# A change to a kernel

A Trainium2 kernel in raw Bass. Each change is traced through the code before it is run; then its result is given, and at the end why.

## The inputs

From the reference program:

~~~python
D_MODEL = 1024
BATCH = 1
SEQ = 128
DEPTH = 2
DEC_BATCH = 1
DEC_SEQ = 256
PAST_LEN = 128
GRID_W = 64
N_MOD = 6
EPS = 1e-6
POOL_WIDTH = 256
POOL_GROUPS = 4
POOL_GROUP_CH = POOL_WIDTH // POOL_GROUPS
POOL_WINDOWS = (2, 4, 8, 16)
SSD_WIDTH = 256
SSD_HEAD_DIM = 64
SSD_HEADS = SSD_WIDTH // SSD_HEAD_DIM
SSD_GROUPS = 2
SSD_STATE = 128
SSD_CONV = 5
SSD_CHUNK = 128
SSD_CONV_CH = SSD_WIDTH + 2 * SSD_GROUPS * SSD_STATE
ATT_HEADS = 4
ATT_HEAD_DIM = 64
ATT_QK = 2 * ATT_HEAD_DIM
ATT_V = 2 * ATT_HEAD_DIM
ATT_WIDTH = ATT_HEADS * ATT_V
Q_BLOCK = 128
ROPE_THETA = 10000.0
MIX_WIDTH = POOL_WIDTH + SSD_WIDTH + ATT_WIDTH
IN_COLS = POOL_WIDTH + SSD_WIDTH + SSD_CONV_CH + 2 * SSD_HEADS + 2 * ATT_HEADS * ATT_QK + ATT_HEADS * ATT_V
PEER_HEADS = 8
PEER_KEYS = 128
PEER_EXPERTS = PEER_KEYS * PEER_KEYS
PEER_TOPK = 16
PEER_QDIM = 256
PEER_HALF = PEER_QDIM // 2
PEER_BLOCK = 128
kernel_name = "hybrid_pool_ssd_diffattn_peer_dit_step"
~~~

The reference program's inputs, by name, type and shape:

~~~text
x_prompt: float32 [1, 128, 1024]
x_sample: float32 [1, 256, 1024]
cache_attn_k: float32 [1, 2, 128, 4, 128]
cache_attn_v: float32 [1, 2, 128, 4, 128]
state_ssd_fwd: float32 [1, 2, 4, 64, 128]
state_ssd_bwd: float32 [1, 2, 4, 64, 128]
c: float32 [1, 1024]
c_ctx: float32 [1024]
mod_w: float32 [2, 1024, 6144]
mod_b: float32 [2, 6144]
norm1_w: float32 [2, 1024]
norm2_w: float32 [2, 1024]
w_in: float32 [2, 1024, 2824]
pool_w: float32 [2, 4, 64, 64]
pool_scale: float32 [2, 256]
ssd_conv_w: float32 [2, 768, 5]
ssd_conv_b: float32 [2, 768]
ssd_A_log: float32 [2, 2, 4]
ssd_dt_bias: float32 [2, 2, 4]
ssd_D: float32 [2, 2, 4]
ssd_norm_w: float32 [2, 256]
attn_lambda: float32 [2, 4, 64]
attn_subln_w: float32 [2, 128]
w_out: float32 [2, 1024, 1024]
peer_wq: float32 [2, 1024, 2048]
peer_keys: float32 [2, 2, 8, 128, 128]
peer_u: float32 [2, 16384, 1024]
peer_v: float32 [2, 16384, 1024]
final_norm_w: float32 [1024]
~~~

## The kernel

This version passes the check below. Parts that the changes do not touch are left out, as marked.

~~~python
from contextlib import ExitStack
import numpy as np
import concourse.bass as bass
from concourse import mybir
ALU = mybir.AluOpType
ACT = mybir.ActivationFunctionType
F32 = mybir.dt.float32
U32 = mybir.dt.uint32
AX_X = mybir.AxisListType.X
P = 128
D = 1024
DB = D // P
DEPTH = 2
EPS = 1e-6
POOL_WINDOWS = (2, 4, 8, 16)
GRID_W = 64
SSD_HEADS = 4
CONV_BLOCKS = 6
TAPS = 5
ATT_HEADS = 4
ATT_SCALE = 64 ** -0.5
PEER_HEADS = 8
TOPK = 16
EXPERTS = 128 * 128
PICKS = PEER_HEADS * TOPK
CHUNK = 512
BANKS = 4
RING = 10
UNIT = 4
LOT = 64
SHARE = 16
QUAD = 32
LAG = 19
GAP = 3
CELLS = ((0, 1, 16), (1, 1, 8), (2, 2, 5), (4, 4, 3), (8, 8, 1))
PACKED = sum(rows * columns for _, rows, columns in CELLS)
NEG = -1e30
RANK = 1024.0
LOWEST = -3.0e38
STEPS = 2 * DEPTH
W_SLOTS = 2
W_PLACES = 3
MOD_ORDER = (2, 3, 0, 1, 4, 5, 8, 9, 6, 7, 10, 11)
MOD_SCALES = (2, 3, 8, 9)
MOD_FIRST, MOD_LAST = (2, 4, 10), (1, 7, 11)
MOD_AT = {"summed": (4,), "states": (5,), "scanned": (8,), ("head", 0): (9,), ("head", 1): (6,), ("head", 2): (7,),
          "late": (10, 11)}
def rows_at(j):
    before = [] if j in MOD_FIRST else [MOD_ORDER[MOD_ORDER.index(j) - 1]]
    return before + ([j] if j in MOD_LAST else [])
W_IN = {"pz": (0, 512), "xb0": (512, 512), "xb1": (1024, 264), "q": (1288, 512), "k": (1800, 512), "v": (2312, 512)}
def shape_constants():
    j, i = np.arange(P)[:, None], np.arange(P)[None, :]
    parts = {
# ... lines 55 to 58 left out
        "iota": np.tile(RANK * np.arange(TOPK, dtype=np.float32), (P, 1)),
# ... lines 60 to 72 left out
    parts["lam"] = np.tile(np.array([lam_init + [1.0 - x for x in lam_init]]), (P, 1))
# ... lines 74 to 88 left out
    def __init__(self, sems, known):
        self.sems, self.known, self.reached, self.total = sems, known, {}, {}
    def mark(self, name, *key, n=1):
        self.total[name] = self.total.get(name, 0) + n
        self.reached[name, *key] = self.total[name]
        return self.sems[name], n
    def after(self, name, *key):
        if not self.known:
            return self.sems[name], 1
        return self.sems[name], self.known[name, *key]
EVENTS = """indexed consts_in x_in cond_in cond_ready par_in par_ready bias_in
# ... lines 100 to 103 left out
def build_pass(nc, io, where, known):
    jobs, events = known or ({}, {})
    stack = ExitStack()
    with stack:
        def sb(name, cols, dt=F32, rows=P):
            return stack.enter_context(nc.sbuf_tensor(name, [rows, cols], dt))
        sems = {n: stack.enter_context(nc.semaphore(n)) for n in EVENTS}
        for n in range(BANKS):
            sems["psum_full", n] = stack.enter_context(nc.semaphore(f"psum_full{n}"))
            sems["psum_taken", n] = stack.enter_context(nc.semaphore(f"psum_taken{n}"))
        w_landed = [stack.enter_context(nc.semaphore(f"w_landed{n}")) for n in range(W_PLACES)]
        row_landed = [stack.enter_context(nc.semaphore(f"row_landed{n}")) for n in range(RING + W_SLOTS * DB * CHUNK // D + 33)]
        u_used = stack.enter_context(nc.semaphore("u_used"))
        v_used = stack.enter_context(nc.semaphore("v_used"))
        M = Marks(sems, events)
        mark, after = M.mark, M.after
# ... lines 120 to 129 left out
        mod_rows = sb("mod_rows", CHUNK)
# ... lines 131 to 140 left out
        psum = [stack.enter_context(nc.psum_tensor(f"psum{n}", [P, CHUNK], F32)) for n in range(BANKS)]
        acc = [stack.enter_context(nc.psum_tensor(f"acc{n}", [P, CHUNK], F32)) for n in range(2)]
        h_kept = stack.enter_context(nc.psum_tensor("h_kept", [P, D], F32))
        def c(name, a=0, n=None):
            at, size = where[name]
            return const[:, at + a:at + (size if n is None else a + n)]
# ... lines 147 to 149 left out
        def region(at, n):
            return work[:, at:at + n]
        class Layout:
            pass
        def blocks_of(at, b, n):
            return region(at, b * n).rearrange("p (b n) -> p b n", b=b)
        def latent_layout():
            L = Layout()
# ... lines 158 to 191 left out
        def context_layout(early):
            L = Layout()
# ... lines 194 to 247 left out
        def of_layer(layer):
            return slice(QUAD * layer, QUAD * layer + 24)
        def dots_at(k, t):
            return (sum(st.T for st in steps[:k]) + t) % 2 * PICKS
        vw_places = [held[:, :] for held in vw] + [region(16384 + i * CHUNK, CHUNK) for i in range(2)]
        def vw_of(k, t, q):
            return vw_places[q % (4 if k == STEPS - 1 else 2)]
        def job(pe, *key):
            n = len(numbers)
            numbers[key] = n
            if n >= BANKS:
                pe.wait_ge(sems["psum_taken", n % BANKS], n // BANKS)
            return psum[n % BANKS]
        def number(key):
            return jobs.get(key, 0)
        def bank(*key):
            return psum[number(key) % BANKS]
        def made(*key):
            n = numbers.get(key, number(key))
            return sems["psum_full", n % BANKS], 1
        def full(*key):
            return sems["psum_full", number(key) % BANKS], number(key) // BANKS + 1
        def take(*key):
            took.append(key)
            return sems["psum_taken", number(key) % BANKS], 1
        def taken(*key):
            return sems["psum_taken", number(key) % BANKS], number(key) // BANKS + 1
        class Step:
            def __init__(self, k):
                self.k, self.layer, self.s = k, k // 2, 1 - k % 2
                self.first = k % 2 == 0
                self.lat = self.s == 0
                self.T = 2 - self.s
                self.X = 2 * self.s
                self.N = P * self.T
                self.NK = self.N + (P if self.lat else 0)
                self.early = k == 1
                self.L = layouts[k]
        steps = [Step(k) for k in range(STEPS)]
        chunks = []
        for st in steps:
            k, last = st.k, st.T - 1
            if st.first:
                chunks += [(("mod", st.layer, j), ("mod", st.layer, j)) for j in MOD_ORDER[:4]]
            if not st.early:
                chunks += [(("q", k), ("q", k, last)), (("k", k), ("k", k, last))]
            chunks += [(("v", k), ("v", k, last)),
                       (("xb1", k), ("xb", k, 5)), (("xb0", k), ("xb", k, 3)), (("pz", k), ("pz", k, last))]
            if st.first:
                chunks += [(("mod", st.layer, j), ("mod", st.layer, j)) for j in MOD_ORDER[4:10]]
            chunks += [(("wo", k, cc), ("wo", k, last, cc)) for cc in range(2)]
            chunks += [(("wq", k, cc), ("pq", k, 4 * cc + 3)) for cc in range(4)]
            if k + 1 < STEPS and steps[k + 1].early:
                chunks += [((name, k + 1), (name, k + 1, steps[k + 1].T - 1)) for name in "qk"]
            if st.first:
                chunks += [(("mod", st.layer, j), ("mod", st.layer, j)) for j in MOD_ORDER[10:]]
        chunk_no = {key: n for n, (key, _) in enumerate(chunks)}
        w_places = [held[:, :] for held in wring] + [region(10288, DB * CHUNK)]
# ... lines 306 to 313 left out
        def chunk_line(*key):
            return w_places[w_place[chunk_no[key]]][:, 0:DB * W_IN.get(key[0], (0, CHUNK))[1]]
        def chunk(*key):
            return chunk_line(*key).rearrange("p (b n) -> p b n", b=DB)
        def chunk_landed(*key):
            n = chunk_no[key]
            return w_landed[w_place[n]], 16 * w_filled[n]
        plans = gather_plans(steps)
        stream, after_step = [], {}
        for k, plan in enumerate(plans):
            for name, events in plan.items():
                if name is None:
                    after_step[k] = len(stream)
                stream += [(kind, ek, t, r) for kind, ek, t, i in events if kind in "uv"
                           for r in range(i * UNIT, (i + 1) * UNIT)]
        first_v = next(key for key in stream if key[0] == "v")
        row_no = {key: n for n, key in enumerate(stream)}
        slots = [held[:, :] for held in rows]
        extra = []
        def spare(views, first, last):
            extra.append((range(len(slots), len(slots) + len(views)), first, last))
            slots.extend(views)
        beside_context = [region(10288 + i * D, D) for i in range(7)]
        spare(beside_context, after_step[STEPS - 3], row_no["u", STEPS - 2, 0, 0])
        left_free = [region(i * D, D) for i in range(10)]
        spare(left_free, after_step[STEPS - 2], row_no["u", STEPS - 2, 0, 0])
        spare([wring[i][:, j * D:(j + 1) * D] for i in range(W_SLOTS) for j in range(DB * CHUNK // D)],
              row_no["u", STEPS - 1, 0, 0], len(stream))
        spare([region(i * D, D) for i in range(16)], after_step[STEPS - 1], len(stream))
        slot_of, held_before, filled, last_in = [], {}, {}, {}
        for n in range(len(stream)):
            free = list(range(RING)) + [i for which, first, last in extra if first <= n < last for i in which]
            slot = min(free, key=lambda i: last_in.get(i, -1))
            slot_of.append(slot)
            held_before[n] = last_in.get(slot)
            last_in[slot] = n
            filled[n] = filled.get(held_before[n], 0) + 1
        left_by = {after_step[STEPS - 3]: ("picked", STEPS - 3, 1),
                   after_step[STEPS - 2]: ("picked", STEPS - 2, 0),
                   after_step[STEPS - 1]: ("picked", STEPS - 1, 1)}
        counts = {"u": 0, "v": 0}
        used_after = {}
        for key in stream:
            counts[key[0]] += 1
            used_after[key] = counts[key[0]]
        def row(*key):
            n = row_no[key]
            return slots[slot_of[n]], row_landed[slot_of[n]], 16 * filled[n]
        block = stack.enter_context(nc.Block())
        @block.sync
        def _(sp):
            def load(dst, src, name, *key):
                sp.dma_start(dst, src).then_inc(*mark(name, *key, n=16))
            def load_chunk(*key):
                n = chunk_no[key]
                if w_before[n] is not None:
                    sp.wait_ge(*full(*chunks[w_before[n]][1]))
                kind = key[0]
                if kind == "mod":
                    src, at, width = io["mod_w"][key[1]], key[2] * CHUNK, CHUNK
                elif kind in ("wo", "wq"):
                    src, at, width = io["w_out" if kind == "wo" else "peer_wq"][key[1] // 2], key[2] * CHUNK, CHUNK
                else:
                    src, (at, width) = io["w_in"][key[1] // 2], W_IN[kind]
                sp.dma_start(chunk_line(*key), src[:, DB * at:DB * (at + width)]).then_inc(w_landed[w_place[n]], 16)
            def load_params(layer):
                if layer:
                    last = steps[2 * layer - 1]
                    sp.wait_ge(*taken("pm", last.k, 1))
                    sp.wait_ge(*taken("oT", last.k, last.T - 1))
                load(par[:, 0:456], io["params"][layer], "par_in", layer)
            def modulation(layer, order):
                for j in order:
                    load_chunk("mod", layer, j)
# ... lines 388 to 395 left out
            for st in steps:
# ... lines 397 to 431 left out
                else:
                    sp.wait_ge(*taken("v", k, 0))
                    sp.dma_start(io["new_v"][0, layer].rearrange("n h d -> n (h d)"), st.L.v_nat[0])\
                      .then_inc(*mark("newv", layer, n=16))
                    modulation(layer, MOD_ORDER[4:10])
                load_chunk("wo", k, 0)
# ... lines 438 to 456 left out
            for st in steps[-2:]:
# ... lines 458 to 463 left out
                for t in range(st.T):
                    sp.wait_ge(*after("y_ready", st.k, t))
                    dst = io["y_sample"][0, t * P:(t + 1) * P, :] if st.lat else io["y_prompt"][0]
                    sp.dma_start(dst, x[st.X + t][:, :]).then_inc(*mark("y_out", st.k, t, n=16))
            sp.wait_ge(*after("y_out", STEPS - 1, steps[-1].T - 1))
            sp.wait_ge(*after("newk", DEPTH - 1))
            sp.wait_ge(*after("newv", DEPTH - 1))
            sp.wait_ge(*after("states_out", DEPTH - 1))
        @block.gpsimd
        def _(pool):
            for n, (kind, k, t, r) in enumerate(stream):
                col = (steps[k].X + t) * PICKS
                if kind == "u" and r == 0:
                    pool.wait_ge(*after("indexed", k, t))
                if kind == "v" and r == 0:
                    pool.wait_ge(*after("picked", k, t))
                if n in left_by:
                    pool.wait_ge(*after(*left_by[n]))
                if held_before[n] is not None:
                    before = stream[held_before[n]]
                    pool.wait_ge(u_used if before[0] == "u" else v_used, used_after[before])
                table, at = (io["peer_u"], idx) if kind == "u" else (io["peer_v"], vidx)
                nc.gpsimd.indirect_dma_start(
                    slots[slot_of[n]], None, table,
                    bass.IndirectOffsetOnAxis(ap=at[:, col + r:col + r + 1], axis=0))\
                    .then_inc(row_landed[slot_of[n]], 16)
        @block.tensor
        def _(pe):
            mm, tr = nc.tensor.matmul, nc.tensor.transpose
            def modulation(layer, order):
                if layer == 0 and order[0] == MOD_ORDER[0]:
                    pe.wait_ge(*after("consts_in"))
                    pe.wait_ge(*after("cond_ready"))
                for j in order:
                    p = job(pe, "mod", layer, j)
                    pe.wait_ge(*chunk_landed("mod", layer, j))
                    w = chunk("mod", layer, j)
                    for b in range(DB):
                        g = b % 4 * QUAD
                        ins = mm(p[g:g + QUAD, :], cond3[:, b, :], w[:, b, :], start=(b < 4), stop=(b >= 4))
                    ins.then_inc(*made("mod", layer, j))
                    for done in rows_at(j):
                        add_groups(layer, done)
                    yield ("mod", j)
            def add_groups(layer, j):
                p = job(pe, "modr", layer, j)
                pe.wait_ge(*taken("mod", layer, j))
                mm(p[of_layer(layer), :], c("rows_of", 22 - 2 * j, 24), mod_part, start=True, stop=True)\
                    .then_inc(*made("modr", layer, j))
            def widen(st, vec, name):
                for half in range(2):
                    p = job(pe, name, st.k, vec, half)
                    at = QUAD * st.layer + 2 * (2 * vec + half) + st.s
                    mm(p[:, :], ident[of_layer(st.layer), at:at + 1].broadcast_to([24, P]), mod_rows[of_layer(st.layer), :],
                       start=True, stop=True).then_inc(*made(name, st.k, vec, half))
            def widen_first(st):
                pe.wait_ge(*after("mod_whole", st.layer, 0))
                widen(st, 1, "mod_a")
                widen(st, 0, "mod_b")
            def widen_second(st):
                pe.wait_ge(*after("mod_whole", st.layer, 1))
                widen(st, 2, "mod_g1")
                widen(st, 4, "mod_a")
                widen(st, 3, "mod_b")
            def modulate_at(st, point):
                if st.first:
                    for _ in modulation(st.layer, MOD_AT[point]):
                        pass
            def turn_h(st, which, only=None):
                name = ("hT1", "hT2")[which]
                for t in range(st.T) if only is None else (only,):
                    pe.wait_ge(*after(("h1", "h2")[which], st.k, t))
                    for half in range(2):
                        p = job(pe, name, st.k, t, half)
                        for i in range(4):
                            b = 4 * half + i
                            ins = tr(p[:, i * P:(i + 1) * P], hn[st.X + t][:, b * P:(b + 1) * P], ident)
                        ins.then_inc(*made(name, st.k, t, half))
            def project(st, name, n, slot=0, key=None):
                k = st.k
                key = key or (name, k)
                pe.wait_ge(*chunk_landed(*key))
                w = chunk(*key)
                for t in range(st.T):
                    jk = (name, k, t)
                    p = job(pe, *jk)
                    for b in range(DB):
                        ins = mm(p[:, 0:n], st.L.hT[0][:, b, t * P:(t + 1) * P], w[:, b, slot:slot + n],
                                 start=(b == 0), stop=(b == DB - 1))
                    ins.then_inc(*made(*jk))
            def conv_project(st, blocks, key):
                pe.wait_ge(*chunk_landed(*key))
                w = chunk(*key)
                for i, bb in enumerate(blocks):
                    p = job(pe, "xb", st.k, bb)
                    for b in range(DB):
                        ins = mm(p[:, 0:st.N], w[:, b, i * P:(i + 1) * P], st.L.hT[0][:, b, 0:st.N],
                                 start=(b == 0), stop=(b == DB - 1))
                    ins.then_inc(*made("xb", st.k, bb))
            def opening(st):
                k, T = st.k, st.T
                yield "start"
                widen_first(st)
                yield "h"
                turn_h(st, 0)
                pe.wait_ge(*taken("hT1", k, T - 1, 1))
                project(st, "q", CHUNK)
                yield ("in", 0)
                project(st, "k", CHUNK)
                yield ("in", 1)
            def dense(st):
                k, T, N = st.k, st.T, st.N
                project(st, "v", CHUNK)
                yield ("in", 2)
                yield "rope"
                project(st, "dt", 8, slot=256, key=("xb1", k))
                conv_project(st, range(4, 6), ("xb1", k))
                yield ("in", 3)
                conv_project(st, range(4), ("xb0", k))
                yield ("in", 4)
                yield "dt"
                project(st, "pz", CHUNK)
                yield ("in", 5)
                p = job(pe, "cum", k)
# ... lines 588 to 685 left out
                def scores_of(t, h):
                    for m in range(2):
                        p = job(pe, "s", k, t, h, m)
                        mm(p[:, 0:st.NK], st.L.qT[64 * m:64 * m + 64, h, t * P:(t + 1) * P], st.L.kT[64 * m:64 * m + 64, h, 0:st.NK],
                           start=True, stop=True).then_inc(*made("s", k, t, h, m))
# ... lines 691 to 759 left out
                modulate_at(st, "late")
            def gather(kind, k, t, i):
                if kind == "s" and t == 0 and i == PICKS // SHARE - 1:
                    pe.wait_ge(*taken("modr", steps[k].layer, MOD_ORDER[-1]))
                    widen(steps[k], 5, "mod_g2")
                if kind != "v":
                    return
                if i == 0 and ("v", k, t, 0) != first_v:
                    pe.wait_ge(*after("acc_free", *previous_tile(steps, k, t)))
                r = i * UNIT
# ... lines 770 to 773 left out
                for _, landed, count in four:
                    pe.wait_ge(landed, count)
                for half in range(2):
                    for j in range(4):
                        at = (r + j) % SHARE * QUAD
                        ins = mm(acc[half][QUAD * j:QUAD * (j + 1), :], w[:, at:at + QUAD],
                                 four[j][0][:, half * CHUNK:(half + 1) * CHUNK], start=(r == 0), stop=(r + 4 == PICKS))
                        if half:
                            ins.then_inc(v_used, 1)
            run_beside(steps, plans, lambda layer: modulation(layer, MOD_ORDER[:4]), opening, dense, gather)
        @block.scalar
        def _(act):
            A = nc.scalar.activation
            def take_rows(layer, j):
                n = MOD_ORDER.index(j)
                if n or layer:
                    act.wait_ge(*full("modr", *((layer, MOD_ORDER[n - 1]) if n else (layer - 1, MOD_ORDER[-1]))))
                if layer and not n:
                    act.wait_ge(*after("picked", 2 * layer - 1, steps[2 * layer - 1].T - 1))
                act.wait_ge(*full("mod", layer, j))
                A(mod_part, bank("mod", layer, j)[:, :], ACT.Copy).then_inc(*take("mod", layer, j))
            def widen(st, vec, name, dst):
                for half in range(2):
                    act.wait_ge(*full(name, st.k, vec, half))
                    ins = A(dst[:, half * CHUNK:(half + 1) * CHUNK], bank(name, st.k, vec, half)[:, :], ACT.Copy)
                    ins.then_inc(*take(name, st.k, vec, half))
            def widen_first(st):
                if st.k:
                    act.wait_ge(*after("h2", st.k - 1, steps[st.k - 1].T - 1))
                widen(st, 1, "mod_a", mod_a)
                widen(st, 0, "mod_b", mod_b)
            def widen_second(st):
                if st.k:
                    act.wait_ge(*after("x_mid", st.k - 1, steps[st.k - 1].T - 1))
                widen(st, 2, "mod_g1", mod_g1)
                act.wait_ge(*after("h1", st.k, st.T - 1))
                widen(st, 4, "mod_a", mod_a)
                widen(st, 3, "mod_b", mod_b)
            def modulation(layer):
                for j in MOD_ORDER[:4]:
                    take_rows(layer, j)
                    yield ("mod", j)
            def modulate_at(st, point):
                if st.first:
                    for j in MOD_AT[point]:
                        take_rows(st.layer, j)
            def carry(dst, src, *key, scale=1.0):
                act.wait_ge(*full(*key))
                A(dst, src, ACT.Copy, scale=scale).then_inc(*take(*key))
            def square(st, which, only=None):
                for t in range(st.T) if only is None else (only,):
                    if which == 0:
                        if st.k == 0:
                            act.wait_ge(*after("x_in", 2))
                        elif st.k == 1:
                            act.wait_ge(*after("x_in", 1))
                        else:
                            act.wait_ge(*after("x_new", st.k - 2, t))
                    else:
                        act.wait_ge(*after("x_mid", st.k, t))
                    A(hn[st.X + t][:, :], x[st.X + t][:, :], ACT.Square, accum_out=ss[:, t:t + 1])\
                        .then_inc(*mark("ss", st.k, which, t))
            def turn_h(st, which, only=None):
                name = ("hT1", "hT2")[which]
                for t in range(st.T) if only is None else (only,):
                    for half in range(2):
                        carry(st.L.hT[which][:, 4 * half:4 * half + 4, t * P:(t + 1) * P],
                              bank(name, st.k, t, half)[:, :].rearrange("p (b n) -> p b n", b=4), name, st.k, t, half)
            def opening(st):
                k, T = st.k, st.T
                square(st, 0)
                yield "start"
                widen_first(st)
                yield "h"
                turn_h(st, 0)
                if k and st.lat:
                    act.wait_ge(*after("newv", st.layer))
                for name, where_to in (("q", 0), ("k", 512)):
                    for t in range(T):
                        carry(st.L.qk[t][:, where_to:where_to + 512], bank(name, k, t)[:, :], name, k, t)
                    yield ("in", where_to // 512)
            def dense(st):
                k, T, N = st.k, st.T, st.N
                for t in range(T):
                    carry(st.L.v_nat[t], bank("v", k, t)[:, :], "v", k, t)
                yield ("in", 2)
                yield "rope"
                for t in range(T):
                    carry(dtraw[:, 8 * t:8 * t + 8], bank("dt", k, t)[:, 0:8], "dt", k, t)
                for b in (4, 5):
                    carry(st.L.xraw[:, b, 2:2 + N], bank("xb", k, b)[:, 0:N], "xb", k, b)
                yield ("in", 3)
                for b in range(4):
                    carry(st.L.xraw[:, b, 2:2 + N], bank("xb", k, b)[:, 0:N], "xb", k, b)
                yield ("in", 4)
                if st.first:
# ... lines 870 to 926 left out
                def exps(i):
                    t, h = heads[i]
                    act.wait_ge(*after("mx", k, t, h))
                    for m in range(2):
                        A(st.L.prob[i % 2][m][:, 0:st.NK], bank("s", k, t, h, m)[:, 0:st.NK], ACT.Exp,
                          bias=mx[i % 2][:, m:m + 1], scale=ATT_SCALE,
                          accum_out=sums[i % 2][:, m:m + 1]).then_inc(*take("s", k, t, h, m))
# ... lines 934 to 954 left out
                if not st.lat:
                    act.wait_ge(*after("newv", st.layer))
                turn_h(st, 1)
                for b in range(16):
# ... lines 959 to 972 left out
                modulate_at(st, "late")
            def gather(kind, k, t, i):
                if kind == "s" and t == 0 and i == PICKS // SHARE - 1:
                    if k:
                        act.wait_ge(*after("x_new", k - 1, steps[k - 1].T - 1))
                    widen(steps[k], 5, "mod_g2", mod_g2)
                if kind != "g":
                    return
                at = dots_at(k, t) + i * LOT
                act.wait_ge(*after("act_done", k, t, i))
                A(dots[:, at:at + LOT], dots[:, at:at + LOT], ACT.Gelu_apprx_tanh).then_inc(*mark("gelu", k, t, i))
            act.wait_ge(*after("cond_in"))
            A(cond[:, :], cond[:, :], ACT.Silu).then_inc(*mark("cond_ready"))
            run_beside(steps, plans, modulation, opening, dense, gather)
        @block.vector
        def _(dve):
            V = nc.vector
            done = [0]
            def d(ins):
                done[0] += 1
                ins.then_inc(sems["v_step"], 1)
            def settle():
                dve.wait_ge(sems["v_step"], done[0])
# ... lines 996 to 1018 left out
            def take_rows(layer, j):
                lane = of_layer(layer)
                for done in rows_at(j):
                    if layer == 0 and done == MOD_ORDER[0]:
                        dve.wait_ge(*after("bias_in"))
                    dve.wait_ge(*full("modr", layer, done))
                    V.tensor_tensor(mod_rows[lane, :], mod_rows[lane, :], bank("modr", layer, done)[lane, :], ALU.add)\
                        .then_inc(*take("modr", layer, done))
                    dve.wait_ge(*taken("modr", layer, done))
                    for n in range(2):
                        if done == MOD_LAST[n]:
# ... lines 1030 to 1032 left out
                            dve.wait_ge(*after("mod_whole", layer, n))
            def modulation(layer):
                for j in MOD_ORDER[:4]:
                    take_rows(layer, j)
                    yield ("mod", j)
            def modulate_at(st, point):
                if st.first:
                    for j in MOD_AT[point]:
                        take_rows(st.layer, j)
            def modulate(st, which, only=None):
                name = ("h1", "h2")[which]
                for t in range(st.T) if only is None else (only,):
                    dve.wait_ge(*after("ss", st.k, which, t))
                    inverse_rms(rstd[:, t:t + 1], ss[:, t:t + 1], D)
                    h = hn[st.X + t][:, :]
                    dve.wait_ge(*taken("mod_a", st.k, 4 if which else 1, 1))
                    d(V.scalar_tensor_tensor(h, x[st.X + t][:, :], rstd[:, t:t + 1], mod_a[:, :], ALU.mult, ALU.mult))
                    settle()
                    dve.wait_ge(*taken("mod_b", st.k, 3 if which else 0, 1))
                    V.tensor_tensor(h, h, mod_b[:, :], ALU.add).then_inc(*mark(name, st.k, t))
# ... lines 1053 to 1067 left out
            def regroup(make, to, at, n):
                for j in range(4):
                    for m in range(4):
                        make(to[QUAD * m:QUAD * (m + 1), at + j:at + n:4], j, m)
            def choose(st, t):
# ... lines 1073 to 1137 left out
                dve.wait_ge(*after("indexed", k, t))
                regroup(lambda out, j, m: d(V.tensor_copy(out, idx[QUAD * j:QUAD * (j + 1), at + m:at + PICKS:4])),
                        vidx, at, PICKS)
                bv = st.L.best_v.rearrange("p (h k) -> p h k", h=PEER_HEADS)
# ... lines 1142 to 1147 left out
                d(V.tensor_reduce(e_sum, bv, AX_X, ALU.add))
                settle()
                d(V.reciprocal(e_sum, e_sum))
                settle()
                V.tensor_tensor(gates[:, at:at + PICKS].rearrange("p (h k) -> p h k", h=PEER_HEADS), bv,
                                e_sum.unsqueeze(2).broadcast_to([P, PEER_HEADS, TOPK]), ALU.mult)\
                    .then_inc(*mark("picked", k, t))
                dve.wait_ge(*after("picked", k, t))
                yield ("exp", t)
            def opening(st):
                yield "start"
                modulate(st, 0)
                yield "h"
                yield ("in", 0)
                yield ("in", 1)
            def dense(st):
                k, T, N = st.k, st.T, st.N
                yield ("in", 2)
                if st.lat:
                    for t in range(T):
                        dve.wait_ge(*taken("q", k, t))
                        dve.wait_ge(*taken("k", k, t))
                        q4 = st.L.qk[t].rearrange("p (u x s i) -> p u x s i", u=16, x=2, s=2)
                        r4 = st.L.rope_tmp.rearrange("p (u x s i) -> p u x s i", u=16, x=2, s=2)
                        sin = c("sin", 64 * t, 64).rearrange("p (x s i) -> p x s i", x=2, s=2)
# ... lines 1173 to 1175 left out
                        settle()
                        q3 = st.L.qk[t].rearrange("p (u i) -> p u i", u=16)
                        d(V.tensor_tensor(q3, q3, c("cos", 64 * t, 64).unsqueeze(1).broadcast_to([P, 16, 64]), ALU.mult))
                        settle()
                        V.tensor_tensor(st.L.qk[t], st.L.qk[t], st.L.rope_tmp, ALU.add).then_inc(*mark("rope", k, t))
                        dve.wait_ge(*after("rope", k, t))
                yield "rope"
# ... lines 1183 to 1276 left out
                    V.tensor_tensor(st.L.enter1, st.L.enter1, bank("st", k)[:, :], ALU.add).then_inc(*take("st", k))
# ... lines 1278 to 1331 left out
                def row_max(i):
                    t, h = heads[i]
                    for m in range(2):
                        dve.wait_ge(*full("s", k, t, h, m))
                        d(V.reduce_max(mx[i % 2][:, m:m + 1], bank("s", k, t, h, m)[:, 0:st.NK], AX_X))
                    settle()
                    V.tensor_scalar(mx[i % 2], mx[i % 2], -ATT_SCALE, None, ALU.mult).then_inc(*mark("mx", k, t, h))
# ... lines 1339 to 1390 left out
            def share(k, t, q):
# ... lines 1392 to 1399 left out
                V.tensor_tensor(vw_of(k, t, q).rearrange("p (g t) -> p g t", t=QUAD),
                                c("quad").unsqueeze(1).broadcast_to(wide),
                                wv[:, q * SHARE:(q + 1) * SHARE].unsqueeze(2).broadcast_to(wide), ALU.mult)\
                    .then_inc(*mark("vw", k, t, q))
            def gather(kind, k, t, i):
                st = steps[k]
                n = st.X + t
# ... lines 1407 to 1452 left out
                        d(V.tensor_tensor(ss[:, 3:4], ss[:, 2:3], ss[:, 3:4], ALU.add))
                        settle()
                        inverse_rms(rstd[:, 3:4], ss[:, 3:4], D)
                        dve.wait_ge(*after("fw_in", k))
                        V.scalar_tensor_tensor(x[n][:, :], x[n][:, :], rstd[:, 3:4], (mod_a if st.lat else hn[st.X])[:, :],
                                               ALU.mult, ALU.mult).then_inc(*mark("y_ready", k, t))
                        dve.wait_ge(*after("y_ready", k, t))
                    dve.sem_inc(*mark("acc_free", k, t))
            dve.wait_ge(*after("consts_in"))
            run_beside(steps, plans, modulation, opening, dense, gather)
    assert sorted(map(str, took)) == sorted(map(str, numbers)), "each psum job is taken once"
    return numbers, M.reached
def previous_tile(steps, k, t):
    if t:
        return k, t - 1
    return k - 1, steps[k - 1].T - 1
def pauses_of(st):
    T = st.T
    names = []
    if st.first and st.k:
        names += [(("mod", j), 8) for j in MOD_ORDER[:4]]
    if not st.early:
        names += [("start", 0), ("h", 5 * T)]
        names += [(("in", i), w * T) for i, w in enumerate((10, 7))]
    names += [(("in", 2), 7 * T), ("rope", 0)]
    names += [(("in", i), w * T) for i, w in ((3, 4.5), (4, 7))]
    names += [("dt", 4), (("in", 5), 7 * T), ("conv", 7), ("xw", 9)]
    for t in range(T):
        names += [(("decay", t), 3), (("seg", t), 14)]
    names += [("y", 3)]
    names += [(("head", i), 6) for i in range(T * ATT_HEADS)]
    names += [("wo", 9)]
    names += [(("mid", t), 14 if t == 0 else 10) for t in range(T)]
    names += [(("wq", i), (10 if i == 0 else 7) * T) for i in range(4)]
    for t in range(T):
        names += [(("ps", t), 6)]
        names += [(("choose", t, i), w) for i, w in enumerate((15, 10, 9, 5, 8, 3, 5, 10))]
        names += [(("exp", t), 2)]
    return names
BESIDE_LATENT = {
# ... lines 1493 to 1502 left out
BESIDE_OPENING = {"h": "u0 u1", ("in", 0): "u2 u3 u4", ("in", 1): "u5", ("in", 2): "u6 u7", ("in", 3): "u8 u9", ("in", 4): "u10"}
def beside_latent(st, early):
    texts = dict(BESIDE_LATENT) if early else BESIDE_LATENT | BESIDE_OPENING | {"dt": "u11"}
    return {name: [(word[0], st.k, 0, int(word[1:])) for word in text.split()] for name, text in texts.items()}
def events_two(st):
    per, lots = PICKS // UNIT, LOT // UNIT
    at = {}
    def put(slot, rank, *event):
        at.setdefault(slot, []).append((rank, event))
    for t in range(st.T):
        first = t * per
        behind = first + LAG + t * GAP
# ... lines 1515 to 1524 left out
ROOM = 0.8
EARLY = 8
def spread(plan, names, events):
    whole, so_far, done = sum(w for _, w in names), 0.0, 0
    for name, weight in names:
        so_far += weight
        upto = int(len(events) * so_far / whole + 1e-6)
        plan.setdefault(name, [])
        plan[name] = plan[name] + events[done:upto]
        done = max(done, upto)
def gather_plans(steps):
    plans, left = [], []
    for k in range(len(steps) + 1):
# ... lines 1538 to 1540 left out
        def part(first, last):
            return names[labels.index(first):labels.index(last) + 1]
        if k and k < len(steps) and steps[k].T == 2:
# ... lines 1544 to 1547 left out
            left = left[EARLY:]
        elif k and k < len(steps):
            most = int(len(left) * ROOM)
            spread(plan, names, left[:most])
            plan[None] = left[most:]
            left = []
        elif k:
            plan[None] = left
        else:
            left = []
        plan.setdefault(None, [])
        plans.append(plan)
    return plans
BEFORE = {("wq", 1): ("start",), ("wq", 2): ("h",), ("ps", 0): (("in", 0), ("in", 1))}
def run_beside(steps, plans, modulation, opening, dense, gather):
    def work(st):
        following = steps[st.k + 1] if st.k + 1 < len(steps) else None
        ahead = opening(following) if following and following.early else None
        if st.first:
            for name in modulation(st.layer):
                if st.k:
                    yield name
        if not st.early:
            yield from opening(st)
        for name in dense(st):
            yield name
            for expected in BEFORE.get(name, ()) if ahead else ():
                assert next(ahead) == expected
        if ahead:
            assert next(ahead, None) is None
    for k, plan in enumerate(plans):
        def beside(name):
            for event in plan.get(name, []):
                gather(*event)
        if k < len(steps):
            seen = []
            for name in work(steps[k]):
                seen.append(name)
                beside(name)
            assert seen == [n for n, _ in pauses_of(steps[k])], seen
        beside(None)
PLAIN = ["x_prompt", "x_sample", "cache_attn_v", "peer_u", "peer_v", "final_norm_w"]
def by_chunks(w, widths):
    at, parts = 0, []
    for width in widths:
        part = w[:, :, at:at + width].reshape(DEPTH, DB, P, width)
        parts.append(part.transpose(0, 2, 1, 3).reshape(DEPTH, P, DB * width))
        at += width
    return np.concatenate(parts, 2)
def laid_out(inputs):
# ... lines 1598 to 1603 left out
    for layer in range(DEPTH):
# ... lines 1605 to 1619 left out
    def columns(at, a, n):
        params[:, :, at:at + n] = a.reshape(DEPTH, n, P).transpose(0, 2, 1)
    def same(at, a, n):
        params[:, :, at:at + n] = a.reshape(DEPTH, 1, n)
# ... lines 1624 to 1635 left out
OUTPUTS = {"y_prompt": (1, 128, 1024), "y_sample": (1, 256, 1024), "new_k": (1, DEPTH, 128, 4, 128),
           "new_v": (1, DEPTH, 128, 4, 128), "new_f": (1, DEPTH, 4, 64, 128), "new_b": (1, DEPTH, 4, 64, 128)}
def declare(nc, arrays):
    io = {name: nc.dram_tensor(name + "_in", a.shape, F32, kind="ExternalInput").ap() for name, a in arrays.items()}
    for name, shape in OUTPUTS.items():
        io[name] = nc.dram_tensor(name + "_out", shape, F32, kind="ExternalOutput").ap()
    for name in ("peer_u", "peer_v"):
        io[name] = io[name].rearrange("l e d -> (l e) d")
    return io
def kernel(**inputs):
    import concourse.bacc as bacc
    from concourse.bass_utils import run_bass_kernel_spmd
    where, const, band_lat, band_ctx = shape_constants()
    arrays = laid_out({name: np.asarray(a) for name, a in inputs.items()})
    arrays |= {"const": const, "band_lat": band_lat, "band_ctx": band_ctx}
    known = None
    for _ in range(2):
        nc = bacc.Bacc("TRN2", target_bir_lowering=False, num_devices=1)
        known = build_pass(nc, declare(nc, arrays), where, known)
    r = run_bass_kernel_spmd(nc, [{name + "_in": a for name, a in arrays.items()}], core_ids=[0]).results[0]
    return tuple(r[name + "_out"] for name in OUTPUTS)
~~~

## The check

Each version is built for the chip and then run in the instruction-level simulator with its race detector on. The run must end, and the outputs must be finite and agree with the reference within bounds. A version can fail by a data race, a semaphore race, a deadlock, NaN or inf, wrong values, a read of memory that it has not written, or a refusal by the build. The simulator fills memory that was never written with NaN and refuses most reads of bytes that still belong to an earlier tile.

## Change 1, to the kernel above

~~~diff
--- before.py
+++ after.py
@@ -282,6 +282,7 @@
                 self.N = P * self.T
                 self.NK = self.N + (P if self.lat else 0)
                 self.early = k == 1
+                self.ahead = k == 3
                 self.L = layouts[k]
         steps = [Step(k) for k in range(STEPS)]
         chunks = []
@@ -334,8 +335,9 @@
             extra.append((range(len(slots), len(slots) + len(views)), first, last))
             slots.extend(views)
         beside_context = [region(10288 + i * D, D) for i in range(7)]
-        spare(beside_context, after_step[STEPS - 3], row_no["u", STEPS - 2, 0, 0])
-        left_free = [region(i * D, D) for i in range(10)]
+        spare(beside_context[:3], after_step[STEPS - 3], after_step[STEPS - 2])
+        spare(beside_context[3:], after_step[STEPS - 3], row_no["u", STEPS - 2, 0, 0])
+        left_free = [region(i * D, D) for i in range(2, 10)]
         spare(left_free, after_step[STEPS - 2], row_no["u", STEPS - 2, 0, 0])
         spare([wring[i][:, j * D:(j + 1) * D] for i in range(W_SLOTS) for j in range(DB * CHUNK // D)],
               row_no["u", STEPS - 1, 0, 0], len(stream))
@@ -539,12 +541,12 @@
                             b = 4 * half + i
                             ins = tr(p[:, i * P:(i + 1) * P], hn[st.X + t][:, b * P:(b + 1) * P], ident)
                         ins.then_inc(*made(name, st.k, t, half))
-            def project(st, name, n, slot=0, key=None):
+            def project(st, name, n, slot=0, key=None, only=None):
                 k = st.k
                 key = key or (name, k)
                 pe.wait_ge(*chunk_landed(*key))
                 w = chunk(*key)
-                for t in range(st.T):
+                for t in range(st.T) if only is None else (only,):
                     jk = (name, k, t)
                     p = job(pe, *jk)
                     for b in range(DB):
@@ -560,16 +562,25 @@
                         ins = mm(p[:, 0:st.N], w[:, b, i * P:(i + 1) * P], st.L.hT[0][:, b, 0:st.N],
                                  start=(b == 0), stop=(b == DB - 1))
                     ins.then_inc(*made("xb", st.k, bb))
+            def tile_ahead(st):
+                pe.wait_ge(*taken("modr", st.layer, MOD_ORDER[-1]))
+                widen_first(st)
+                turn_h(st, 0, 0)
+                pe.wait_ge(*taken("hT1", st.k, 0, 1))
+                project(st, "q", CHUNK, only=0)
+                project(st, "k", CHUNK, only=0)
             def opening(st):
                 k, T = st.k, st.T
+                behind = 1 if st.ahead else None
                 yield "start"
-                widen_first(st)
+                if not st.ahead:
+                    widen_first(st)
                 yield "h"
-                turn_h(st, 0)
+                turn_h(st, 0, behind)
                 pe.wait_ge(*taken("hT1", k, T - 1, 1))
-                project(st, "q", CHUNK)
+                project(st, "q", CHUNK, only=behind)
                 yield ("in", 0)
-                project(st, "k", CHUNK)
+                project(st, "k", CHUNK, only=behind)
                 yield ("in", 1)
             def dense(st):
                 k, T, N = st.k, st.T, st.N
@@ -780,7 +791,7 @@
                                  four[j][0][:, half * CHUNK:(half + 1) * CHUNK], start=(r == 0), stop=(r + 4 == PICKS))
                         if half:
                             ins.then_inc(v_used, 1)
-            run_beside(steps, plans, lambda layer: modulation(layer, MOD_ORDER[:4]), opening, dense, gather)
+            run_beside(steps, plans, lambda layer: modulation(layer, MOD_ORDER[:4]), opening, tile_ahead, dense, gather)
         @block.scalar
         def _(act):
             A = nc.scalar.activation
@@ -839,17 +850,25 @@
                     for half in range(2):
                         carry(st.L.hT[which][:, 4 * half:4 * half + 4, t * P:(t + 1) * P],
                               bank(name, st.k, t, half)[:, :].rearrange("p (b n) -> p b n", b=4), name, st.k, t, half)
+            def tile_ahead(st):
+                square(st, 0, 0)
+                widen_first(st)
+                turn_h(st, 0, 0)
+                act.wait_ge(*after("newv", st.layer))
+                for name, where_to in (("q", 0), ("k", 512)):
+                    carry(st.L.qk[0][:, where_to:where_to + 512], bank(name, st.k, 0)[:, :], name, st.k, 0)
             def opening(st):
                 k, T = st.k, st.T
-                square(st, 0)
+                square(st, 0, 1 if st.ahead else None)
                 yield "start"
-                widen_first(st)
+                if not st.ahead:
+                    widen_first(st)
                 yield "h"
-                turn_h(st, 0)
+                turn_h(st, 0, 1 if st.ahead else None)
                 if k and st.lat:
                     act.wait_ge(*after("newv", st.layer))
                 for name, where_to in (("q", 0), ("k", 512)):
-                    for t in range(T):
+                    for t in (1,) if st.ahead else range(T):
                         carry(st.L.qk[t][:, where_to:where_to + 512], bank(name, k, t)[:, :], name, k, t)
                     yield ("in", where_to // 512)
             def dense(st):
@@ -983,7 +1002,7 @@
                 A(dots[:, at:at + LOT], dots[:, at:at + LOT], ACT.Gelu_apprx_tanh).then_inc(*mark("gelu", k, t, i))
             act.wait_ge(*after("cond_in"))
             A(cond[:, :], cond[:, :], ACT.Silu).then_inc(*mark("cond_ready"))
-            run_beside(steps, plans, modulation, opening, dense, gather)
+            run_beside(steps, plans, modulation, opening, tile_ahead, dense, gather)
         @block.vector
         def _(dve):
             V = nc.vector
@@ -1154,9 +1173,11 @@
                     .then_inc(*mark("picked", k, t))
                 dve.wait_ge(*after("picked", k, t))
                 yield ("exp", t)
+            def tile_ahead(st):
+                modulate(st, 0, 0)
             def opening(st):
                 yield "start"
-                modulate(st, 0)
+                modulate(st, 0, 1 if st.ahead else None)
                 yield "h"
                 yield ("in", 0)
                 yield ("in", 1)
@@ -1459,7 +1480,7 @@
                         dve.wait_ge(*after("y_ready", k, t))
                     dve.sem_inc(*mark("acc_free", k, t))
             dve.wait_ge(*after("consts_in"))
-            run_beside(steps, plans, modulation, opening, dense, gather)
+            run_beside(steps, plans, modulation, opening, tile_ahead, dense, gather)
     assert sorted(map(str, took)) == sorted(map(str, numbers)), "each psum job is taken once"
     return numbers, M.reached
 def previous_tile(steps, k, t):
@@ -1559,7 +1580,7 @@
         plans.append(plan)
     return plans
 BEFORE = {("wq", 1): ("start",), ("wq", 2): ("h",), ("ps", 0): (("in", 0), ("in", 1))}
-def run_beside(steps, plans, modulation, opening, dense, gather):
+def run_beside(steps, plans, modulation, opening, tile_ahead, dense, gather):
     def work(st):
         following = steps[st.k + 1] if st.k + 1 < len(steps) else None
         ahead = opening(following) if following and following.early else None
@@ -1585,6 +1606,8 @@
                 seen.append(name)
                 beside(name)
             assert seen == [n for n, _ in pauses_of(steps[k])], seen
+        if k + 1 < len(steps) and steps[k + 1].ahead:
+            tile_ahead(steps[k + 1])
         beside(None)
 PLAIN = ["x_prompt", "x_sample", "cache_attn_v", "peer_u", "peer_v", "final_norm_w"]
 def by_chunks(w, widths):
~~~

### Trace

**Step 1, the diff in order.**
- `Step.ahead = k == 3`: a flag for the layer 1 latent step (`s = 0`, `T = 2`, `X = 0`).
- Spare slots: the first three `beside_context` views (work columns 10288 to 13360) end at `after_step[2]`. The other four (13360 to 17456) keep their old end. `left_free` drops rows 0 and 1 and now covers 2048 to 10240.
- `project` gains `only`.
- PE `tile_ahead`: a wait on `modr`, jobs `mod_a`/`mod_b`, `hT1` tile 0, then `q` and `k` tile 0. `opening` of step 3 keeps tile 1.
- ACT `tile_ahead`: `square` into `hn[0]` and `ss[:,0:1]`, the widening into `mod_a`/`mod_b`, `hT[0]` tile 0 and `qk[0]`. `opening` keeps tile 1.
- DVE `tile_ahead`: `modulate(st, 0, 0)`; `opening` keeps tile 1.
- `run_beside` takes the function and calls it after step 2's work, before `beside(None)`.

**Step 2, the flag and the call.** The call condition is true only at k = 2, since `steps[3].ahead` is set. `beside(None)` at k = 2 runs what is left of step 1's gathers, so tile 0 of step 3 comes before them. `tile_ahead` yields nothing, so `assert seen == ...` is unaffected. All three `run_beside` calls pass the new argument in the right place.

**Step 3, slot counts.** Before: 10 + 7 + 10 + 16 + 16 = 59, equal to `RING + 16 + 33`. After: 10 + 3 + 4 + 8 + 16 + 16 = 57. `row_landed` has 59 entries, so every index exists. The greedy slot choice is recomputed, together with `held_before` and `filled`.

**Step 4, can a gathered row still sit in 10288 to 13360 when `hT[0]` is written?** ACT writes `hT[0]` only after `full("hT1", 3, 0, 0)`. That job follows `wait_ge(*after("h1", st.k, t))` on PE, and `h1` comes from DVE after its u reads, with `settle()` between. PE's v matmuls complete in program order, as the Trainium skill's TensorE page states. The old rows are therefore read before the overwrite.

**Step 5, `hT[0]` against the leftover rows.** Pool, after `picked(2,0)`, now fills only 2048 to 10240 and 13360 to 17456, beside the ring. `hT[0]` has 8 × 256 = 2048 columns and fits in the freed 3072; `qk[0]` has 1024 columns, which fits the freed 0 to 2048. `latent_layout` is left out, so their actual offsets cannot be confirmed. Context data in 0 to 2048 was already free once `picked(2,0)` held, because the old Pool code overwrote it after that wait. ACT's writes of `hT[0]` and `qk[0]` follow `h1(3,0)`, which DVE makes after its own wait on `picked(2,0)`.

**Step 6, does ACT's first wait hang?** `square(st, 0, 0)` waits for `x_new(1, 0)`. If that mark lay in the leftovers, DVE would stop inside `tile_ahead` on `ss(3,0)` and never reach it. Per tile there are 128/4 = 32 u and 32 v events, 8 s, 2 g, 2 w and 1 x. Two tiles give 154. If the eight EARLY events come off first, 146 remain and `int(146 * 0.8)` = 116, hence 124 done before the leftovers. Tile 0's v events start at rank 19 and end near 50. By then about 51 u, 32 v and some 13 others have run, about 96. Tile 0 ends with more than 20 events to spare. `events_two` is partly left out, so this is an estimate, but the margin is wide.

**Step 7, `hn[0]`, `x[0]`, `ss`, `rstd`.** Leftovers belong to tile 1 of step 1, so n = 1: they use neither `hn[0]` nor `x[0]`. The new accesses use index 0. `ss[:,0:1]` was last read for step 2's second norm; ACT has since passed `h2(2,0)` through the `hT2` carries. The visible gather norm code uses columns 2 and 3.

**Step 8, `mod_a`, `mod_b`, `mod_rows`.** ACT still waits for `h2` of step 2 before it rewrites `mod_a` and `mod_b`. Does PE read `mod_rows` while DVE still adds? `tile_ahead` waits `taken("modr", 1, 11)`, and `rows_at(11)` gives [10, 11], so 11 is the last addition. `widen_first` also waits `mod_whole(1, 0)`. `mod_g2` is widened only for `t == 0`, and that s event of step 1 precedes the split by the count in step 6.

**Step 9, PSUM jobs.** PE order is `mod_a` ×2, `mod_b` ×2, `hT1` ×2, `q`, `k`: eight jobs over four banks. ACT takes them in that order. At the fifth job PE waits for a take of the first bank, and ACT has no later dependency before it. DVE needs `taken("mod_a", 3, 1, 1)` and `taken("mod_b", 3, 0, 1)`, both ahead of `hT1`. No cycle appears. Tile 1 makes each remaining job once, so the final assertion on `took` holds. The leftover v matmuls use `acc`, which are separate PSUM tensors.

**Step 10, weight chunks.** Both q and k must be resident, because q's last job is now in `opening`. Chunk v must wait for `("q", 3, 1)`. With at least two places, k can replace a finished `mod` chunk while q stays. The exact places are in lines left out. The SP lines 397 to 431 are also left out: whether SP issues q and k for step 3 behind a wait on leftover gathers, or treats `h1(3,0)` as proof that they are over, cannot be read.

**Step 11, removed or moved waits.** ACT's `newv` wait stands before the new `qk[0]` carry; SP issues that DMA in step 2 after `taken("v", 2, 0)`, so it can be met. `hT1` tile 0 is waited for before q tile 0, and tile 1 before q tile 1. The rope code waits `taken` of q and k for each t, and the `known` values are rebuilt. Marks of `ss` and `h1` still rise in each engine's own order, tile 0 before tile 1.

**Step 12, weighing.** The riskiest new access is ACT's write of `hT[0]` and `qk[0]` while Pool fills leftover rows. It is closed by the `range(2, 10)` and `beside_context[:3]` split, given the unseen offsets. The next risk is the unseen SP order. No printed line leads to a fault, so the forecast is that the version passes.

Verdict before the run: it passes the check (chance of passing: 77 in 100).

### Result

The version passed the check. It also gave the right result on a Trainium2 chip.

## Why change 1 passed

A near version failed with a data race:

~~~text
RaceCondition: Single-core race (core 0)
READ(mod_rows) without proper synchronization with prior op WRITE(mod_rows) which is DVE instruction #2163, but this READ is only synchronized with DVE instructions through #2162.
Prior Instruction I-15335 : DVE TensorTensor wait:S[psum_full2]>=82 out=[dt.float32@mod_rows_set+16384:[[512, 24], [1, 512]]] in=[dt.float32@mod_rows_set+16384:[[512, 24], [1, 512]], dt.float32@psum2_set+16384:[[512, 24], [1, 512]]] op=AluOpType.add  update:S[psum_taken2]++1
[cut]
~~~

From that version to this one:

~~~diff
--- before.py
+++ after.py
@@ -564,4 +564,5 @@
                     ins.then_inc(*made("xb", st.k, bb))
             def tile_ahead(st):
+                pe.wait_ge(*taken("modr", st.layer, MOD_ORDER[-1]))
                 widen_first(st)
                 turn_h(st, 0, 0)
~~~

`tile_ahead` moves step 3's `widen_first` on PE to just after step 2's "late" modulation. `widen` reads all 24 partitions of `mod_rows[of_layer(st.layer), :]`. DVE's `take_rows` rewrites the same 24 partitions at each addition, the last being job 11 of layer 1, where `rows_at(11)` is [10, 11].

The wait on `mod_whole` 0 is no cover, because it follows the addition of `MOD_LAST[0]`, job 1, and later additions still write the lane. The closing line is `pe.wait_ge(*taken("modr", st.layer, MOD_ORDER[-1]))`, met by the increment on that last addition.

The near version differs only by that line. Its message names a DVE `TensorTensor` add into `mod_rows_set+16384`, 24 partitions, which is 32 × 512, layer 1's lane. The read is synchronized only through #2162, one short of #2163. The add is likely that of job 10 and the reader likely one of the widening matmuls; the cut message does not print it.

The rule comes from the code and the message. The Trainium skill's overview likewise says that engines order each other only through semaphores. Before the change the leftover gathers stood between the additions and `widen_first`; their waits on DVE likely gave the order, and those lines are partly left out.

The trace in hindsight. The forecast was right. Step 8 decided it: it asked whether PE reads `mod_rows` while DVE adds, and closed this with the `taken("modr", 1, 11)` wait. Step 12 ranked the work region as the riskier place; the near run shows the `mod_rows` read was the one a single line guarded.

Step 3 is false: "10 + 7 + 10 + 16 + 16 = 59, equal to `RING + 16 + 33`". The weight ring gives 2 × 4 = 8 views, so it is 10 + 7 + 10 + 8 + 16 = 51, equal to 10 + 8 + 33. After the change it is 49, not "57", against 51 semaphores, so the conclusion stands.

Steps 5, 6 and 10 rested on left-out layouts, event lists and SP lines; step 6's margin was an estimate. The pass settles those doubts for this build.

To carry over. When a reader of a shared buffer is moved ahead of other work, find the last write to any byte it reads and wait on an increment that covers that write. A mark set after an earlier part became whole does not cover later in-place additions to the same rows.
